# A change to a kernel

A Trainium2 kernel in raw Bass. Each change is traced through the code before it is run; then its result is given, and at the end why.

## The inputs

From the reference program:

~~~python
D_MODEL = 2048
BATCH = 1
SEQ = 256
DEPTH = 1
N_META = 16
BLOCK_Q = 128
D_MIX = D_MODEL
D_ATTN = D_MIX // 2
D_CONV = D_MIX - D_ATTN
ATTN_HEAD_DIM = 128
N_ATTN_HEADS = D_ATTN // ATTN_HEAD_DIM
CONV_GROUP_DIM = 128
N_CONV_GROUPS = D_CONV // CONV_GROUP_DIM
GROUP_DIM = 128
N_GROUPS = D_MIX // GROUP_DIM
CONV_WIDTH = 3
D_FF = -(-8 * D_MODEL // (3 * 256)) * 256
D_IN = 3 * D_ATTN + 3 * D_CONV + N_ATTN_HEADS
EPS = 1e-6
NEG = -1e30
GRID_W = 64
CTX_LEN = 256
MLA_HEADS = 8
MLA_NOPE = 128
MLA_ROPE = 64
MLA_V = 128
MLA_Q_RANK = 512
MLA_KV_RANK = 512
MLA_SCALE = (MLA_NOPE + MLA_ROPE) ** -0.5
ROPE_BASE = 10000.0
NA_HEADS = 4
NA_HEAD_DIM = 128
NA_KH = 8
NA_KW = 16
NA_SCALE = NA_HEAD_DIM ** -0.5
FN_GROUPS = 4
FN_CH = 128
MLA_WIDTH = MLA_HEADS * MLA_V
NA_WIDTH = NA_HEADS * NA_HEAD_DIM
FN_WIDTH = FN_GROUPS * FN_CH
MIX_WIDTH = MLA_WIDTH + NA_WIDTH + FN_WIDTH
IN_SPLITS = (MLA_Q_RANK, MLA_KV_RANK, MLA_ROPE, NA_WIDTH, NA_WIDTH, NA_WIDTH, FN_WIDTH)
def setup_inputs(seed=0):
    out = dict(first_inputs(seed))
    for name, value in second_inputs(seed + 1).items():
        if name != "x":
            out[name + "_2"] = value
    return out
def setup_inputs(seed=0):
    import zlib
    import numpy as np
    out = dict(_drawn_inputs(seed))
    spreads = {}
    factors = {'out_gain': 3.505,
     'norm_ffn': 4.808,
     'final_norm': 2.731,
     'g_attn_2': 8.0,
     'g_ffn_2': 4.315,
     'g_q_2': 8.0,
     'g_kv_2': 8.0,
     'na_rpb_2': 8.0,
     'conv_b_2': 4.97,
     'g_final_2': 2.781}
    for name, (base, spread) in spreads.items():
        noise = np.random.default_rng([zlib.crc32(name.encode()), seed]).standard_normal(out[name].shape)
        drawn = base * np.exp(spread * noise) if base else spread * noise
        out[name] = __import__('jax').numpy.asarray(drawn.astype(out[name].dtype))
    for name, factor in factors.items():
        out[name] = (out[name] * factor).astype(out[name].dtype)
    return out
~~~

## The kernel

This version passes the check below. Parts that the changes do not touch are left out, as marked.

~~~python
from contextlib import ExitStack
import numpy as np
import concourse.bass as bass
from concourse import mybir
F32 = mybir.dt.float32
F32R = mybir.dt.float32r
ALU = mybir.AluOpType
ACT = mybir.ActivationFunctionType
AX_X = mybir.AxisListType.X
P = 128
D = 2048
KT = D // P
NX = 256
NM = 16
N1 = NM + NX
HEADS = 8
F = 5632
FT = F // P
EPS = 1e-6
# ... lines 20 to 25 left out
RING = 4
# ... lines 27 to 38 stand in the diff
    out = []
    for part, its in (("a", 8), ("b", 8), ("c", 6)):
        out.append(Layer("up" + tag + part, its, 2, 4, mod=2 * mod))
        if part == "c":
            out.append(Layer("dn" + tag + part, 2, 4, 3, mod=mod, loop=tag == "1"))
# ... lines 44 to 63 stand in the diff
               ("g_ffn", 16), ("g_final", 16), ("g_q", 4), ("g_kv", 4), ("c", 16), ("c_ctx", 16),
               ("b_mod", MOD_TILES), ("conv1", 24), ("conv2_w0", 88), ("conv2_w1", 88), ("conv2_w2", 88),
               ("conv2_b", 88), ("b_f", 1), ("eps", 1)):
    COLS[_n] = (_o, _w)
# ... lines 68 to 74 stand in the diff
_o = TABS["causal"][0]
for _n, _w in (("swap", P), ("cos", NX), ("sin", NX), ("dft_c", 2 * P), ("dft_l_cos", 2 * NX),
               ("dft_l_sin", 2 * NX), ("na_mask", 64)):
    TABS[_n] = (_o, _w)
    _o += _w
N_TABS = _o
def build(nc, tokens, ctx_tokens, cols_d, tables1_d, tables2_d, wf_d, stream, mod_stream, na_bias_d, w_fnet_d, out):
    stack = ExitStack()
    with stack:
        def sem(name):
            return stack.enter_context(nc.semaphore(name))
# ... lines 86 to 93 left out
        def keep(name, shape, dt=F32):
            offset = top[0]
            top[0] += -(-4 * int(np.prod(shape[1:])) // 64) * 64
            return at(name, shape, dt, offset), offset
        raw, _ = keep("raw", [P, RING, CW])
# ... lines 99 to 114 stand in the diff
        sq = at("sq", [P, 2, 4 * N1], F32, o_work)
        xn = at("xn", [P, 2, 4 * N1], F32, o_work)
        tmp = at("tmp", [P, 4, HW], F32, o_work)
        tot = at("tot", [P, 4, HW], F32, o_work + 4096)
# ... lines 119 to 128 left out
        fl = at("fl", [P, 3, N1], F32, o)
        p1 = at("p1", [P, 2, 2, N1], F32, o_work)
# ... lines 131 to 166 left out
        p2 = at("p2", [P, 2, 2, 2 * NX], F32, o_work)
# ... lines 168 to 170 left out
        ps = stack.enter_context(nc.psum_tensor("ps", [P, 8, 512], F32))
        def col(name, i=0, n=1):
            return cols[:, COLS[name][0] + i:COLS[name][0] + i + n]
        def dcol(name, expr):
            return cols[:, bass.ds(expr + COLS[name][0], 1)]
        def tab(name):
            return tabs[:, TABS[name][0]:TABS[name][0] + TABS[name][1]]
        ident, ones = tab("ident"), tab("ones")
        causal = tab("causal").rearrange("p (a n) -> p a n", a=2)
# ... lines 180 to 182 left out
        tokens_in, tables_in, ctx_in, late_in = sem("tokens_in"), sem("tables_in"), sem("ctx_in"), sem("late_in")
# ... lines 184 to 189 left out
        bank_free = sem("bank_free")
        res_done = sem("res_done")
        wm_full = [sem(f"wm_full{s}") for s in range(2)]
        wm_used = sem("wm_used")
        wm_op = sem("wm_op")
        accf_ready = sem("accf_ready")
        mod_sum = sem("mod_sum")
        mod_done = sem("mod_done")
        gm_done = sem("gm_done")
        sq_ready, sq_used = sem("sq_ready"), sem("sq_used")
        stat_ready, std_ready, rstd_ready = sem("stat_ready"), sem("std_ready"), sem("rstd_ready")
# ... lines 201 to 207 stand in the diff
        rsum_ready, p_ready = sem("rsum_ready"), sem("p_ready")
        pt_psum, pt_ready, o_ready, y_ready = sem("pt_psum"), sem("pt_ready"), sem("o_ready"), sem("y_ready")
# ... lines 210 to 217 left out
        s2_ready, s2_half, max2_ready, nmax2_ready = sem("s2_ready"), sem("s2_half"), sem("max2_ready"), sem("nmax2_ready")
        s2_bias = sem("s2_bias")
        exp2_ready, rsum2_ready, p2_ready = sem("exp2_ready"), sem("rsum2_ready"), sem("p2_ready")
        pt2_psum, pt2_ready, o2_ready = sem("pt2_psum"), sem("pt2_ready"), sem("o2_ready")
        rot_psum, rot_step, rope_ready, krm_zero = sem("rot_psum"), sem("rot_step"), sem("rope_ready"), sem("krm_zero")
        out_done = sem("out_done")
        NORMS = {}
        nb = ns = 0
        for name, n, batches, tiles in (("mix", N1, 4, 4), ("ffn1", NX, 4, 4), ("ctx", NX, 4, 4), ("final1", NX, 4, 4),
                                        ("attn2", NX, 4, 4), ("kv", 2 * NX, 2, 2), ("q", NX, 1, 4),
                                        ("ffn2", NX, 4, 4), ("final2", NX, 4, 4)):
# ... lines 229 to 235 left out
        for ly in LAYERS:
# ... lines 237 to 240 left out
        for ly in LAYERS:
# ... lines 242 to 245 left out
        for ly in LAYERS:
# ... lines 247 to 256 left out
        def ahead(ly, it, hf, j):
            k = ly.base + RING + hf * ly.c + j
            if not ly.loop and k + it * ly.cpi >= N_CHUNKS:
                return None
            if ly.loop:
                return k + it * ly.cpi, k % RING, k // RING + it * (ly.cpi // RING)
# ... lines 263 to 268 stand in the diff
            sp_.dma_start(h[:, :, :], tokens).then_inc(tokens_in, 16)
            sp_.dma_start(cols[:, :], cols_d).then_inc(tables_in, 16)
            sp_.dma_start(tabs[:, 0:N_TABS1], tables1_d).then_inc(tables_in, 16)
            sp_.dma_start(wf[:, :, :], wf_d).then_inc(tables_in, 16)
            def load(v, slot):
                sp_.wait_ge(lo_done, v + 1)
                sp_.dma_start(raw[:, slot, :], stream[bass.ds(v, 1)].rearrange("a p n -> p (a n)"))\
                   .then_inc(raw_full[slot], 16)
            def load_mod(m, slot):
                sp_.wait_ge(wm_used, m + 1)
                sp_.dma_start(wm[:, slot, :], mod_stream[bass.ds(m, 1)].rearrange("a p n -> p (a n)"))\
                   .then_inc(wm_full[slot], 16)
            for v in range(RING):
                load(v, v)
            for ly in LAYERS:
                def body(it, ly=ly):
                    for hf in range(ly.halves):
                        for j in range(ly.c):
# ... lines 287 to 302 stand in the diff
            sp_.wait_ge(x_final, 2 * KT)
            sp_.dma_start(out, hx).then_inc(out_done, 16)
            sp_.wait_ge(out_done, 16)
        @block.scalar
        def _(act):
            def split_hi(v, slot, turn):
                act.wait_ge(raw_full[slot], 16 * (turn + 1))
                act.wait_ge(chunk_used, v + 1)
                act.activation(hi[:, slot, :], raw[:, slot, :], ACT.Copy).then_inc(hi_done, 1)
            def prepare(ly, it, hf):
                for j in range(ly.c):
# ... lines 314 to 319 stand in the diff
                    bank = (2 * hf + t) % 4
                    n = CONCAT[ly.name] + it * ly.tpi + 2 * hf + t
                    if not ly.loop and n >= 4 or ly.loop and CONCAT[ly.name] >= 4:
                        pass
                    act.activation(tmp[:, bank, :], ps[:, bank, NX:2 * NX], ACT.Copy).then_inc(tmp_ready, 1)
            def norm_squares(name, src, ready):
                k, b0, n, batches, tiles = NORMS[name]
# ... lines 327 to 338 left out
            def norm_hi(name, dst, shift=None):
                _, _, n, batches, tiles = NORMS[name]
                for b in range(batches):
                    act.wait_ge(xn_ready, SPLIT[name] + b + 1)
                    src = xn[:, b % 2, 0:tiles * n].rearrange("p (k n) -> p k n", k=tiles)
                    if shift is None:
                        act.activation(dst(b), src, ACT.Copy).then_inc(xs_hi, 1)
                    else:
                        for k in range(tiles):
                            ins = act.activation(dst(b)[:, k, :], src[:, k, :], ACT.Identity,
                                                 bias=shift(b * tiles + k))
                        ins.then_inc(xs_hi, 1)
            act.wait_ge(tables_in, 48)
            act.activation(csilu[:, :], cols[:, COLS["c"][0]:COLS["c"][0] + 2 * KT], ACT.Silu).then_inc(silu_c_done, 1)
            norm_squares("mix", lambda b: h[:, 4 * b:4 * b + 4, :], [(tokens_in, 16)])
            for v in range(RING):
                split_hi(v, v, 0)
# ... lines 356 to 367 stand in the diff
            act.wait_ge(f_dve, 1)
            act.activation(fl[0:HEADS, 1, :], fl[0:HEADS, 0, :], ACT.Abs).then_inc(f_act, 1)
            act.wait_ge(f_act, 1)
            act.activation(fl[0:HEADS, 2, :], fl[0:HEADS, 1, :], ACT.Exp, scale=-1.0).then_inc(f_act, 1)
            act.wait_ge(f_act, 2)
            act.activation(fl[0:HEADS, 1, :], fl[0:HEADS, 2, :], ACT.Ln, bias=1.0).then_inc(f_act, 1)
            for i, bank in enumerate((0, 1, 2, 3, 6, 7)):
                rows = P if i < 4 else N1 - 2 * P
                act.wait_ge(vt_ready, i + 1)
                act.activation(vtok[0:rows, i // 2, 512 * (i % 2):512 * (i % 2) + 512], ps[0:rows, bank, :],
                               ACT.Copy).then_inc(vtok_ready, 1)
            def exps(hd):
                for qt in range(2):
                    u = 2 * hd + qt
# ... lines 382 to 397 stand in the diff
            act.wait_ge(y_ready, HEADS)
# ... lines 399 to 407 left out
            act.activation(std[0:16, 0:NX], ps[0:16, 2, 0:NX], ACT.Sqrt, bias=cols[0:16, COLS["eps"][0]:COLS["eps"][0] + 1],
                           scale=1.0 / P).then_inc(gn_std, 1)
# ... lines 410 to 457 left out
            for g in range(FN_GROUPS):
                act.wait_ge(fn_a, g + 1)
                act.activation(ab[:, g % 2, :, :], ps[:, 4:6, 0:2 * P], ACT.Copy).then_inc(fn_ab, 1)
                act.wait_ge(fn_c, g + 1)
                act.activation(ysb[:, 4 + g, 0, :], ps[:, 7, 0:NX], ACT.Copy).then_inc(y2_hi, 1)
            norm_squares("kv", lambda b: zj[:, 2 * b:2 * b + 2, :], [(bank_free, LY["kr"].tbase + 4)])
            norm_squares("q", lambda b: zx[:, 0:4, :], [(bank_free, LY["vn"].tbase + 4)])
            def attend(first, heads, scale, local):
                def exps2(hd):
                    for qt in range(2):
# ... lines 468 to 483 stand in the diff
                        act.wait_ge(o2_ready, n)
                    for qt in range(2):
# ... lines 486 to 499 stand in the diff
            plain(LY["uk"])
            plain(LY["uv"])
            residual(LY["uq"])
            attend(NA_HEADS, HEADS, MLA_SCALE, False)
# ... lines 504 to 513 left out
        def _(pe):
# ... lines 515 to 560 left out
            def by_token(ly, hf, xs):
# ... lines 562 to 564 left out
                for j in range(ly.c):
                    slot = weights(ly, 0, hf, j)
                    for t, bank in enumerate(banks):
                        for k in range(4):
# ... lines 569 to 571 left out
                            acc_ = ps[:, bank, 0:HW]
                            pe.matmul(acc_, x_hi, hi[:, slot, w], start=kt == 0, stop=False)
                            pe.matmul(acc_, x_lo, hi[:, slot, w], start=False, stop=False)
                            ins = pe.matmul(acc_, x_hi, lo[:, slot, w], start=False, stop=kt == 4 * ly.c - 1)
# ... lines 576 to 586 stand in the diff
                k, b0, n, batches, tiles = NORMS[name]
                if k >= 1:
                    pe.wait_ge(std_ready, k)
                for b in range(batches):
                    pe.wait_ge(sq_ready, b0 + b + 1)
# ... lines 592 to 599 left out
            for b in range(4):
                pe.wait_ge(xn_ready, b + 1)
                for k in range(4):
                    ins = pe.matmul(ps[0:HEADS, 5, 0:N1], wf[:, 4 * b + k, :], xn[:, b % 2, k * N1:k * N1 + N1],
                                    start=b == 0 and k == 0, stop=b == 3 and k == 3)
# ... lines 605 to 617 stand in the diff
                    bank = 2 * kt + g if kt < 2 else 6 + g
                    for k in range(4):
                        ins = pe.transpose(ps[0:rows, bank, k * P:k * P + P],
                                           z[:, 16 + 4 * g + k, kt * P:kt * P + rows], ident)
# ... lines 622 to 639 stand in the diff
                else:
                    pe.wait_ge(pt_ready, hd)
                for qt in range(2):
                    for kt in range(2):
                        pe.transpose(ps[:, 6, kt * NX + qt * P:kt * NX + qt * P + P],
# ... lines 645 to 650 stand in the diff
                for kt in range(3):
                    rows = P if kt < 2 else N1 - 2 * P
# ... lines 653 to 664 stand in the diff
                pe.matmul(ps[0:16, 2, 0:NX], tabs[:, e0:e0 + 16], sq[:, (g // 4) % 2, (g % 4) * NX:(g % 4) * NX + NX],
                          start=g == 0, stop=g == 15).then_inc(gn_stat, 1)
            pe.wait_ge(gn_r, 1)
            for g in range(16):
                if g == 0:
                    pe.wait_ge(y_ready, HEADS)
# ... lines 671 to 739 left out
            def attend(first, heads, score_terms, values, y0):
# ... lines 741 to 753 stand in the diff
                        pe.wait_ge(pt2_ready, n)
                    for qt in range(2):
                        for kt in range(4):
# ... lines 757 to 774 stand in the diff
            pe.wait_ge(y2_ready, FN_GROUPS + NA_HEADS)
# ... lines 776 to 778 left out
            pe.wait_ge(bank_free, LY["uv"].tbase + 4)
# ... lines 780 to 802 left out
        def _(dve):
            def split_lo(v, slot):
# ... lines 805 to 856 stand in the diff
                dve.wait_ge(tmp_ready, CONCAT[ly.name] + it * ly.tpi + 2 * hf + t + 1)
                dve.tensor_tensor(dst, ps[:, bank, 0:NX], tmp[:, bank, :], ALU.add).then_inc(bank_free, 1)
            def whole(ly, it, hf, t):
                return ly.tbase + it * ly.tpi + 2 * hf + t + 5
            def norm_scale(name):
                k, _, n, _, _ = NORMS[name]
                dve.wait_ge(std_ready, k + 1)
                dve.reciprocal(rstd[:, 0:n], std[:, 0:n]).then_inc(rstd_ready, 1)
            def norm_apply(name, src, gain, dst_hi, dst_lo, shift=None, also=None):
                k0, _, n, batches, tiles = NORMS[name]
# ... lines 867 to 898 left out
            dve.memset(att[:, 0, :], 0.0).then_inc(lo_done, RING)
            dve.memset(att[:, 1, :], 0.0).then_inc(chunk_used, RING)
            dve.memset(att[:, 2, :], 0.0).then_inc(bank_free, 4)
# ... lines 902 to 907 stand in the diff
# ... lines 908 to 910 left out
# ... lines 911 to 917 stand in the diff
            dve.wait_ge(f_used, 4)
            dve.tensor_scalar(fl[0:HEADS, 0, :], ps[0:HEADS, 5, 0:N1],
                              cols[0:HEADS, COLS["b_f"][0]:COLS["b_f"][0] + 1], None, ALU.add).then_inc(f_dve, 1)
            dve.wait_ge(f_act, 3)
            dve.wait_ge(f_dve, 1)
            dve.scalar_tensor_tensor(fl[0:HEADS, 2, :], fl[0:HEADS, 0, :], 0.0, fl[0:HEADS, 1, :], ALU.min, ALU.subtract)\
               .then_inc(f_dve, 1)
# ... lines 925 to 934 left out
            def conv_group(g):
# ... lines 936 to 938 left out
                dve.tensor_scalar(dst, z[:, 32 + g, NM - 2:N1 - 2], col("conv1", g), None, ALU.mult).then_inc(conv_step, 1)
# ... lines 940 to 943 left out
                dve.scalar_tensor_tensor(dst, z[:, 32 + g, NM:N1], col("conv1", 16 + g), dst, ALU.mult, ALU.add)\
# ... lines 945 to 963 stand in the diff
                    dve.reciprocal(att[:, 2, u:u + 1], att[:, 1, u:u + 1]).then_inc(rsum_ready, 1)
                for qt in range(2):
                    u = 2 * hd + qt
# ... lines 967 to 972 stand in the diff
# ... lines 973 to 1084 left out
            window = tab("na_mask").rearrange("p (a n) -> p a n", a=1).to_broadcast([P, 32, 64])
# ... lines 1086 to 1104 stand in the diff
                            dve.wait_ge(s2_bias, u + 1)
# ... lines 1106 to 1116 stand in the diff
                        dve.reciprocal(att[:, 2, u % 16:u % 16 + 1], att[:, 1, u % 16:u % 16 + 1]).then_inc(rsum2_ready, 1)
                    for qt in range(2):
                        u = 2 * (first + hd) + qt
                        dve.wait_ge(rsum2_ready, u + 1)
                        dve.tensor_scalar(p2[:, hd % 2, qt, :], p2[:, hd % 2, qt, :], att[:, 2, u % 16:u % 16 + 1], None, ALU.mult)\
                           .then_inc(p2_ready, 1)
                def rest(hd):
                    y = ysb[:, hd] if local else ysa[:, hd]
# ... lines 1125 to 1132 stand in the diff
            norm_scale("kv")
# ... lines 1134 to 1208 left out
def tables():
# ... lines 1210 to 1231 left out
    first = np.clip(w - 8, 0, 48)
    c = np.arange(64)[None, :]
    t["na_mask"] = np.where((c >= first) & (c < first + 16), 0.0, NEG)
# ... lines 1235 to 1242 stand in the diff
    a = {k: np.asarray(v) for k, v in inputs.items()}
    def chunks(w, per=4):
        k, n = w.shape
        width = CW // per
        w = w.reshape(k // (per * P), per, P, n // width, width)
        return w.transpose(3, 0, 2, 1, 4).reshape(-1, P, CW)
    def halves(first, second):
        f, s = chunks(first), chunks(second)
        per = first.shape[0] // (4 * P)
# ... lines 1252 to 1260 left out
    cq, ckv, kr, qn, kn, vn, fn = (w_in2[:, o[i]:o[i + 1]] for i in range(7))
# ... lines 1262 to 1274 left out
    def columns(v):
        return v.reshape(-1, P).T
    conv_w2 = a["conv_w_2"][0]
    b_f = np.zeros((P, 1), np.float32)
    b_f[:HEADS, 0] = a["b_f"][0]
    vectors = {"norm_mix": a["norm_mix"], "out_gain": a["out_gain"], "norm_ffn": a["norm_ffn"],
               "final_norm": a["final_norm"], "g_attn": a["g_attn_2"], "g_ffn": a["g_ffn_2"], "g_final": a["g_final_2"],
               "g_q": a["g_q_2"], "g_kv": a["g_kv_2"], "c": a["c_2"], "c_ctx": a["c_ctx_2"], "b_mod": a["b_mod_2"],
               "conv1": a["conv_w"], "conv2_w0": conv_w2[0], "conv2_w1": conv_w2[1], "conv2_w2": conv_w2[2],
               "conv2_b": a["conv_b_2"]}
    packed = [columns(vectors[n]) if n in vectors else b_f if n == "b_f" else np.full((P, 1), EPS, np.float32)
              for n in COLS]
    rpb = a["na_rpb_2"][0]
    padded = np.zeros((NA_HEADS, 15, 127), np.float32)
    padded[:, :, 48:79] = rpb
    toeplitz = np.stack([padded[:, :, 63 - w:127 - w] for w in range(64)], 2)
    bias = np.stack([toeplitz[:, 7 - r:11 - r] for r in range(4)], 1)
    na_bias = bias.reshape(NA_HEADS, 2, 2, 4, 64, 64).transpose(2, 4, 0, 1, 3, 5).reshape(P, NA_HEADS, 2, NX)
    arrays = {
        "tokens": features(np.concatenate([a["meta"], a["x"][0]], 0)),
        "ctx_tokens": features(a["ctx_2"][0]),
        "cols": np.concatenate(packed, 1),
        "tables1": tables()[0],
# ... lines 1298 to 1304 stand in the diff
    nc = bacc.Bacc("TRN2", target_bir_lowering=False, num_devices=1)
# ... lines 1306 to 1314 left out
~~~

## The check

Each version is built for the chip and then run in the instruction-level simulator with its race detector on. The run must end, and the outputs must be finite and agree with the reference within bounds. A version can fail by a data race, a semaphore race, a deadlock, NaN or inf, wrong values, a read of memory that it has not written, or a refusal by the build. The simulator fills memory that was never written with NaN and refuses most reads of bytes that still belong to an earlier tile.

## Change 1, to the kernel above

~~~diff
--- before.py
+++ after.py
@@ -27,12 +27,16 @@
 CW = 1024
 HW = 256
 MOD_TILES = 6 * D // P
-MOD_GROUPS = MOD_TILES // 2
-CTX_GROUPS = 2 * D // HW
+CTX_TILES = 2 * KT
 class Layer:
     def __init__(self, name, its, halves, c, tiles=2, mod=0, ctx=False, loop=True):
         self.name, self.its, self.halves, self.c, self.tiles = name, its, halves, c, tiles
         self.mod, self.ctx, self.loop = mod, ctx, loop and its > 1
+        self.mtiles = 4 if ctx else 2
+        if ctx:
+            self.mod_at = (0, 1, 3, 5, 7, 9, 11, 12)
+        else:
+            self.mod_at = {0: (), 1: (0, 3, 6, 9), 2: (0, 1, 3, 4)}[mod]
         self.cpi = halves * c
         self.tpi = halves * tiles
 def ffn_layers(tag, mod):
@@ -44,20 +48,22 @@
         else:
             out.append(Layer("dn" + tag + part, 4, 2, 4, mod=2 * mod))
     return out
-LAYERS = ([Layer("in1", 12, 2, 4, mod=2, ctx=True), Layer("out1", 4, 2, 4, mod=2, ctx=True)]
+LAYERS = ([Layer("in1", 6, 4, 4, mod=2, ctx=True), Layer("out1", 2, 4, 4, mod=2, ctx=True)]
           + ffn_layers("1", 1)
           + [Layer("joint", 2, 2, 4), Layer("kr", 1, 1, 2, tiles=1), Layer("xonly", 3, 2, 4),
              Layer("vn", 1, 2, 4, tiles=4), Layer("uk", 1, 4, 1), Layer("uv", 1, 4, 1, tiles=4),
              Layer("uq", 1, 6, 1), Layer("out2", 4, 2, 4)]
           + ffn_layers("2", 0))
-_c = _t = _g = 0
+_c = _t = _g = _m = _mt = 0
 for _l in LAYERS:
-    _l.base, _l.tbase, _l.gbase = _c, _t, _g
+    _l.base, _l.tbase, _l.gbase, _l.mbase, _l.mtbase = _c, _t, _g, _m, _mt
     _c += _l.its * _l.cpi
     _t += _l.its * _l.tpi
     _g += _l.its if _l.mod else 0
-N_CHUNKS = _c
-assert _g == MOD_GROUPS
+    _m += _l.its * len(_l.mod_at)
+    _mt += _l.its * _l.mtiles if _l.mod else 0
+N_CHUNKS, MOD_GROUPS, MOD_CHUNKS = _c, _g, _m
+assert _mt == MOD_TILES
 LY = {_l.name: _l for _l in LAYERS}
 COLS, _o = {}, 0
 for _n, _w in (("norm_mix", 16), ("out_gain", 16), ("norm_ffn", 16), ("final_norm", 16), ("g_attn", 16),
@@ -68,7 +74,7 @@
     _o += _w
 N_COLS = _o
 TABS, _o = {}, 0
-for _n, _w in (("ident", P), ("ones", P), ("causal", 2 * N1), ("e31", 31)):
+for _n, _w in (("ident", P), ("ones", P), ("causal", 2 * N1), ("e31", 31), ("one", 1)):
     TABS[_n] = (_o, _w)
     _o += _w
 N_TABS1 = _o
@@ -99,16 +105,17 @@
         hi, _ = keep("hi", [P, RING, CW], F32R)
         lo, _ = keep("lo", [P, RING, CW], F32R)
         wm, o_wm = keep("wm", [P, 2, CW])
-        acc, o_acc = keep("acc", [P, 2, 2, HW])
-        accf, o_accf = keep("accf", [P, 2, HW])
+        acc, o_acc = keep("acc", [P, 2, 2 * HW])
+        accf, o_accf = keep("accf", [P, 2, 2 * HW])
         h, _ = keep("h", [P, KT, N1])
         cols, _ = keep("cols", [P, N_COLS])
         tabs, _ = keep("tabs", [P, N_TABS])
         mod, _ = keep("mod", [P, MOD_TILES])
-        modx, _ = keep("modx", [P, 2 * CTX_GROUPS])
+        modx, _ = keep("modx", [P, CTX_TILES])
         csilu, _ = keep("csilu", [P, 2 * KT])
         gm, _ = keep("gm", [P, 3, KT])
         att, _ = keep("att", [P, 3, 2 * HEADS])
+        cq, _ = keep("cq", [P, 2, HEADS])
         std, _ = keep("std", [P, 2 * NX])
         rstd, _ = keep("rstd", [P, 2 * NX])
         _, o_work = keep("work_slab", [P, 2, 4, N1])
@@ -201,7 +208,7 @@
         xn_ready, xs_hi, xs_ready = sem("xn_ready"), sem("xs_hi"), sem("xs_ready")
         f_used = sem("f_used")
         x_final = sem("x_final")
-        f_act, f_dve = sem("f_act"), sem("f_dve")
+        f_act, f_dve, cq_psum, cq_ready = sem("f_act"), sem("f_dve"), sem("cq_psum"), sem("cq_ready")
         vt_ready, vtok_ready = sem("vt_ready"), sem("vtok_ready")
         q_scaled = sem("q_scaled")
         s_ready, s_taken, max_ready, exp_ready = sem("s_ready"), sem("s_taken"), sem("max_ready"), sem("exp_ready")
@@ -263,6 +270,8 @@
             return k + it * ly.cpi, (k + it * ly.cpi) % RING, (k + it * ly.cpi) // RING
         def last_chunk(ly, it, hf):
             return ly.base + (hf + 1) * ly.c - 1 + it * ly.cpi
+        def score_bank2(hd, qt):
+            return (4 if hd % 2 == 0 else 2) + qt
         block = stack.enter_context(nc.Block())
         @block.sync
         def _(sp_):
@@ -287,16 +296,16 @@
                             a = ahead(ly, it, hf, j)
                             if a is not None:
                                 load(a[0], a[1])
-                            if j < ly.mod:
-                                m = hf * ly.mod + j
-                                load_mod((ly.gbase * 4 + m) + it * 4, m % 2)
+                            if hf * ly.c + j in ly.mod_at:
+                                m = ly.mod_at.index(hf * ly.c + j)
+                                load_mod(ly.mbase + m + it * len(ly.mod_at), m % 2)
                 run(sp_, ly, body)
                 if ly.name == "out1":
                     sp_.wait_ge(gn_ready, 4)
                     sp_.dma_start(cx[:, :, :], ctx_tokens).then_inc(ctx_in, 16)
                     sp_.dma_start(tabs[:, TABS["swap"][0]:N_TABS], tables2_d).then_inc(late_in, 16)
                 if ly.name == "dn1c":
-                    sp_.wait_ge(wm_used, 4 * MOD_GROUPS + 2)
+                    sp_.wait_ge(wm_used, MOD_CHUNKS + 2)
                     sp_.wait_ge(mod_sum, MOD_GROUPS + 1)
                     sp_.dma_start(na[:, :, :, :], na_bias_d).then_inc(late_in, 16)
                     sp_.dma_start(wfn[:, :, :], w_fnet_d).then_inc(late_in, 16)
@@ -314,6 +323,10 @@
                     a = ahead(ly, it, hf, j)
                     if a is not None:
                         split_hi(*a)
+                    if ly.ctx and hf * ly.c + j == ly.mod_at[-1] + 1:
+                        act.wait_ge(wm_used, ly.mbase + (it + 1) * 8 + 2)
+                        act.wait_ge(mod_sum, ly.gbase + it + 1)
+                        act.activation(accf[:, :, :], acc[:, :, :], ACT.Copy).then_inc(accf_ready, 1)
             def second_halves(ly, it, hf):
                 act.wait_ge(chunk_used, last_chunk(ly, it, hf) + 5)
                 for t in range(2):
@@ -356,12 +369,12 @@
             norm_hi("mix", lambda b: xs1[:, 4 * b:4 * b + 4, 0, :])
             ly = LY["in1"]
             def body(it, ly=ly):
-                for hf in range(2):
+                for hf in range(ly.halves):
                     prepare(ly, it, hf)
                     act.wait_ge(chunk_used, last_chunk(ly, it, hf) + 5)
                     for t in range(2):
-                        act.activation(z[:, bass.ds(it * 4 + 2 * hf + t, 1), :].rearrange("p a n -> p (a n)"),
-                                       ps[:, 2 * hf + t, 0:N1], ACT.Copy).then_inc(bank_free, 1)
+                        act.activation(z[:, bass.ds(it * ly.tpi + 2 * hf + t, 1), :].rearrange("p a n -> p (a n)"),
+                                       ps[:, (2 * hf + t) % 4, 0:N1], ACT.Copy).then_inc(bank_free, 1)
             run(act, ly, body)
             act.wait_ge(bank_free, 48 + 4)
             act.activation(z[:, 0:HEADS, NM:N1], z[:, 0:HEADS, NM:N1], ACT.Copy, scale=SCALE1).then_inc(q_scaled, 1)
@@ -382,16 +395,20 @@
                     act.wait_ge(max_ready, u + 1)
                     act.activation(p1[:, hd % 2, qt, :], p1[:, hd % 2, qt, :], ACT.Exp, bias=att[:, 0, u:u + 1],
                                    accum_out=att[:, 1, u:u + 1]).then_inc(exp_ready, 1)
-            def take_y(hd):
+            def take_pt(hd):
                 act.wait_ge(pt_psum, hd + 1)
                 if hd >= 1:
                     act.wait_ge(o_ready, hd)
                 act.activation(pt1[:, 0:2, :], ps[:, 6, :].rearrange("p (k n) -> p k n", k=2), ACT.Copy)
                 act.activation(pt1[0:NM, 2, :], ps[0:NM, 7, 0:NX], ACT.Copy).then_inc(pt_ready, 1)
+            def take_y(hd):
                 act.wait_ge(o_ready, hd + 1)
                 act.activation(z[:, hd, NM:N1], ps[:, hd % 2, 0:NX], ACT.Copy).then_inc(y_ready, 1)
+            exps(0)
             for hd in range(HEADS):
-                exps(hd)
+                if hd + 1 < HEADS:
+                    exps(hd + 1)
+                take_pt(hd)
                 if hd >= 1:
                     take_y(hd - 1)
             take_y(HEADS - 1)
@@ -468,16 +485,16 @@
                         u = 2 * (first + hd) + qt
                         if local:
                             act.wait_ge(s2_ready, u + 1)
-                            act.activation(p2[:, hd % 2, qt, NX:2 * NX], ps[:, 4 + qt, NX:2 * NX], ACT.Copy,
+                            act.activation(p2[:, hd % 2, qt, NX:2 * NX], ps[:, score_bank2(hd, qt), NX:2 * NX], ACT.Copy,
                                            scale=scale).then_inc(s2_half, 1)
                     for qt in range(2):
                         u = 2 * (first + hd) + qt
                         act.wait_ge(nmax2_ready, u + 1)
-                        src = p2[:, hd % 2, qt, :] if local else ps[:, 4 + qt, :]
+                        src = p2[:, hd % 2, qt, :] if local else ps[:, score_bank2(hd, qt), :]
                         act.activation(p2[:, hd % 2, qt, :], src, ACT.Exp, bias=att[:, 0, u % 16:u % 16 + 1],
                                        scale=1.0 if local else scale,
                                        accum_out=att[:, 1, u % 16:u % 16 + 1]).then_inc(exp2_ready, 1)
-                def take(hd):
+                def take_pt2(hd):
                     n = first + hd
                     act.wait_ge(pt2_psum, n + 1)
                     if n >= 1:
@@ -486,14 +503,18 @@
                         ins = act.activation(pt2[:, :, qt * P:qt * P + P],
                                              ps[:, 6 + qt, :].rearrange("p (k n) -> p k n", k=4), ACT.Copy)
                     ins.then_inc(pt2_ready, 1)
-                    act.wait_ge(o2_ready, n + 1)
+                def take_y2(hd):
+                    act.wait_ge(o2_ready, first + hd + 1)
                     y = ysb[:, hd, 0, :] if local else ysa[:, hd, 0, :]
                     act.activation(y, ps[:, hd % 2, 0:NX], ACT.Copy).then_inc(y2_hi, 1)
+                exps2(0)
                 for hd in range(heads):
-                    exps2(hd)
+                    if hd + 1 < heads:
+                        exps2(hd + 1)
+                    take_pt2(hd)
                     if hd >= 1:
-                        take(hd - 1)
-                take(heads - 1)
+                        take_y2(hd - 1)
+                take_y2(heads - 1)
             attend(0, NA_HEADS, NA_SCALE, True)
             norm_hi("kv", lambda b: ckvs[:, 2 * b:2 * b + 2, 0, :])
             norm_hi("q", lambda b: cqs[:, :, 0, :])
@@ -576,11 +597,11 @@
                     ins.then_inc(chunk_used, 1)
             def mod_group(ly, it):
                 g = ly.gbase + it
-                pe.wait_ge(accf_ready, g + 1)
+                pe.wait_ge(accf_ready, g + 2)
                 pe.wait_ge(mod_done, g + 1)
                 for v in range(2 if ly.ctx else 1):
-                    for t in range(2):
-                        ins = pe.matmul(ps[:, 7, 2 * v + t:2 * v + t + 1], accf[:, v, t * P:t * P + P], ones[:, 0:1],
+                    for t in range(ly.mtiles):
+                        ins = pe.matmul(ps[:, 7, 4 * v + t:4 * v + t + 1], accf[:, v, t * P:t * P + P], tab("one"),
                                         start=True, stop=True)
                 ins.then_inc(mod_sum, 1)
             def norm_stats(name):
@@ -605,13 +626,13 @@
                 ins.then_inc(f_used, 1)
             ly = LY["in1"]
             def body(it, ly=ly):
-                for hf in range(2):
+                for hf in range(ly.halves):
                     triple(ly, it, hf, N1, lambda kt: (xs1[:, kt, 0, :], xs1[:, kt, 1, :]),
                            (lambda j: (xs_ready, j + 1)) if hf == 0 else None)
                 mod_group(ly, it)
             run(pe, ly, body)
-            pe.wait_ge(bank_free, LY["in1"].its * 4 + 4)
-            pe.wait_ge(mod_done, 12 + 1)
+            pe.wait_ge(bank_free, LY["out1"].tbase + 4)
+            pe.wait_ge(mod_done, LY["out1"].gbase + 1)
             for kt in range(3):
                 rows = P if kt < 2 else N1 - 2 * P
                 for g in range(2):
@@ -622,18 +643,27 @@
                     ins.then_inc(vt_ready, 1)
             pe.wait_ge(q_scaled, 1)
             pe.wait_ge(f_dve, 5)
+            for qt in range(2):
+                ins = pe.transpose(ps[:, 5, qt * HEADS:qt * HEADS + HEADS], fl[0:HEADS, 0, NM + qt * P:NM + qt * P + P],
+                                   ident[0:HEADS, 0:HEADS])
+            ins.then_inc(cq_psum, 1)
+            def score_bank(hd, qt):
+                return (4 if hd % 2 == 0 else 2) + qt
             def scores(hd):
                 pick = ident[0:HEADS, hd:hd + 1]
                 for qt in range(2):
                     q0 = NM + qt * P
-                    if hd >= 1:
-                        pe.wait_ge(s_taken, 2 * (hd - 1) + qt + 1)
-                    s = ps[:, 4 + qt, 0:N1]
+                    if hd == 0:
+                        pe.wait_ge(cq_ready, 1)
+                    elif hd == 1:
+                        pe.wait_ge(vtok_ready, 4)
+                    else:
+                        pe.wait_ge(s_taken, 2 * (hd - 2) + qt + 1)
+                    s = ps[:, score_bank(hd, qt), 0:N1]
                     pe.matmul(s, z[:, hd, q0:q0 + P], z[:, 8 + hd, :], start=True, stop=False)
-                    pe.matmul(s, fl[0:HEADS, 0, q0:q0 + P], pick.to_broadcast([HEADS, N1]), start=False, stop=False)
                     pe.matmul(s, pick.to_broadcast([HEADS, P]), fl[0:HEADS, 2, :], start=False, stop=True)\
                       .then_inc(s_ready, 1)
-            def mix(hd):
+            def transposed(hd):
                 pe.wait_ge(p_ready, 2 * hd + 2)
                 if hd == 0:
                     pe.wait_ge(vtok_ready, 6)
@@ -645,6 +675,7 @@
                                      p1[:, hd % 2, qt, kt * P:kt * P + P], ident)
                     ins = pe.transpose(ps[0:NM, 7, qt * P:qt * P + P], p1[:, hd % 2, qt, 2 * P:N1], ident)
                 ins.then_inc(pt_psum, 1)
+            def mix(hd):
                 pe.wait_ge(pt_ready, hd + 1)
                 if hd >= 2:
                     pe.wait_ge(y_ready, hd - 1)
@@ -653,12 +684,16 @@
                     ins = pe.matmul(ps[:, hd % 2, 0:NX], vtok[0:rows, kt, hd * P:hd * P + P], pt1[0:rows, kt, :],
                                     start=kt == 0, stop=kt == 2)
                 ins.then_inc(o_ready, 1)
+            scores(0)
+            scores(1)
             for hd in range(HEADS):
-                scores(hd)
-                if hd >= 1:
-                    mix(hd - 1)
-            mix(HEADS - 1)
+                transposed(hd)
+                if hd + 2 < HEADS:
+                    scores(hd + 2)
+                mix(hd)
             for g in range(16):
+                if g == 0:
+                    pe.wait_ge(s_taken, 2 * HEADS)
                 if g % 4 == 0:
                     pe.wait_ge(gn_sq, g // 4 + 1)
                 e0 = TABS["e31"][0] + 15 - g
@@ -741,13 +776,13 @@
                 def scores2(hd):
                     for qt in range(2):
                         u = 2 * (first + hd) + qt
-                        if hd >= 1:
-                            pe.wait_ge(exp2_ready, u - 1)
+                        if hd >= 2:
+                            pe.wait_ge(exp2_ready, u - 3)
                         terms = score_terms(hd, qt)
                         for i, (q, k) in enumerate(terms):
-                            ins = pe.matmul(ps[:, 4 + qt, :], q, k, start=i == 0, stop=i == len(terms) - 1)
+                            ins = pe.matmul(ps[:, score_bank2(hd, qt), :], q, k, start=i == 0, stop=i == len(terms) - 1)
                         ins.then_inc(s2_ready, 1)
-                def mix2(hd):
+                def transposed2(hd):
                     n = first + hd
                     pe.wait_ge(p2_ready, 2 * n + 2)
                     if n >= 1:
@@ -757,18 +792,21 @@
                             ins = pe.transpose(ps[:, 6 + qt, kt * P:kt * P + P],
                                                p2[:, hd % 2, qt, kt * P:kt * P + P], ident)
                     ins.then_inc(pt2_psum, 1)
-                    pe.wait_ge(pt2_ready, n + 1)
+                def mix2(hd):
+                    pe.wait_ge(pt2_ready, first + hd + 1)
                     if hd >= 2:
                         pe.wait_ge(y2_ready, y0 + hd - 1)
                     for kt in range(4):
                         ins = pe.matmul(ps[:, hd % 2, 0:NX], values[:, kt, hd * P:hd * P + P], pt2[:, kt, :],
                                         start=kt == 0, stop=kt == 3)
                     ins.then_inc(o2_ready, 1)
+                scores2(0)
+                scores2(1)
                 for hd in range(heads):
-                    scores2(hd)
-                    if hd >= 1:
-                        mix2(hd - 1)
-                mix2(heads - 1)
+                    transposed2(hd)
+                    if hd + 2 < heads:
+                        scores2(hd + 2)
+                    mix2(hd)
             pe.wait_ge(std_ready, NORMS["q"][0] + 1)
             pe.wait_ge(y2_ready, FN_GROUPS)
             attend(0, NA_HEADS, lambda hd, qt: [(zx[:, 4 + hd, qt * P:qt * P + P], zj[:, 4 + hd, :])], vn, FN_GROUPS)
@@ -805,52 +843,46 @@
                 dve.wait_ge(hi_done, v + 1)
                 dve.tensor_tensor(lo[:, slot, :], raw[:, slot, :], hi[:, slot, :].bitcast(F32), ALU.subtract)\
                    .then_inc(lo_done, 1)
-            def mod_ops(ly):
-                return 32 * min(ly.gbase, CTX_GROUPS) + 16 * max(ly.gbase - CTX_GROUPS, 0)
             def mod_chunk(ly, it, m):
-                vecs = 2 if ly.ctx else 1
-                turn = ly.gbase * 2 + it * 2 + m // 2
-                dve.wait_ge(wm_full[m % 2], 16 * (turn + 1))
-                first_op = mod_ops(ly) + it * 16 * vecs + m * 4 * vecs
-                for k in range(4):
-                    kt = 4 * m + k
-                    for v in range(vecs):
-                        n = first_op + k * vecs + v
-                        w = wm[:, m % 2, k * HW:k * HW + HW]
-                        a = acc[:, v, k % 2, :]
-                        c = csilu[:, v * KT + kt:v * KT + kt + 1]
-                        if kt < 2:
-                            dve.wait_ge(accf_ready, ly.gbase + 1 + it - 1 + 1) if False else None
-                            ins = dve.tensor_scalar(a, w, c, None, ALU.mult)
+                n = ly.mbase + m + it * len(ly.mod_at)
+                dve.wait_ge(wm_full[m % 2], 16 * ((ly.mbase + m) // 2 + 1 + it * (len(ly.mod_at) // 2)))
+                width = 2 * HW if ly.ctx else HW
+                for i in range(4):
+                    k, v = (i // 2, i % 2) if ly.ctx else (i, 0)
+                    kt = (2 if ly.ctx else 4) * m + k
+                    w = wm[:, m % 2, k * width:k * width + width]
+                    a = acc[:, i % 2, 0:width]
+                    c = csilu[:, v * KT + kt:v * KT + kt + 1]
+                    if m == 0 and i < 2:
+                        dve.wait_ge(accf_ready, ly.gbase + 1 + it)
+                        ins = dve.tensor_scalar(a, w, c, None, ALU.mult)
+                    else:
+                        if i == 1:
+                            dve.wait_ge(wm_used, n + 2)
                         else:
-                            dve.wait_ge(wm_op, n - 2 * vecs + 1)
-                            ins = dve.scalar_tensor_tensor(a, w, c, a, ALU.mult, ALU.add)
-                        ins.then_inc(wm_op, 1)
-                dve.wait_ge(wm_op, first_op + 4 * vecs)
-                dve.sem_inc(wm_used, 1)
+                            dve.wait_ge(wm_op, 3 * n + (0 if i == 0 else i - 1))
+                        ins = dve.scalar_tensor_tensor(a, w, c, a, ALU.mult, ALU.add)
+                    ins.then_inc(wm_used if i == 3 else wm_op, 1)
             def mod_hand_over(ly, it):
-                g = ly.gbase + it
-                dve.wait_ge(mod_sum, g + 1)
-                vecs = 2 if ly.ctx else 1
-                dve.tensor_tensor(accf[:, 0:vecs, :], acc[:, 0:vecs, 0, :], acc[:, 0:vecs, 1, :], ALU.add)\
-                   .then_inc(accf_ready, 1)
+                dve.wait_ge(mod_sum, ly.gbase + it + 1)
+                dve.wait_ge(wm_used, ly.mbase + (it + 1) * 4 + 2)
+                dve.tensor_tensor(accf[:, 0, 0:HW], acc[:, 0, 0:HW], acc[:, 1, 0:HW], ALU.add).then_inc(accf_ready, 1)
             def mod_take(ly, it):
-                g = ly.gbase + it
-                b0 = COLS["b_mod"][0]
-                dve.wait_ge(mod_sum, g + 2)
-                bias = cols[:, bass.ds(2 * g + b0, 2)]
+                n, b0 = ly.mtiles, COLS["b_mod"][0]
+                dve.wait_ge(mod_sum, ly.gbase + it + 2)
+                bias = cols[:, bass.ds(it * n + ly.mtbase + b0, n)]
                 if ly.ctx:
-                    dve.tensor_tensor(modx[:, bass.ds(2 * g, 2)], ps[:, 7, 2:4], bias, ALU.add)
-                dve.tensor_tensor(mod[:, bass.ds(2 * g, 2)], ps[:, 7, 0:2], bias, ALU.add).then_inc(mod_done, 1)
+                    dve.tensor_tensor(modx[:, bass.ds(it * n + ly.mtbase, n)], ps[:, 7, 4:4 + n], bias, ALU.add)
+                dve.tensor_tensor(mod[:, bass.ds(it * n + ly.mtbase, n)], ps[:, 7, 0:n], bias, ALU.add).then_inc(mod_done, 1)
             def prepare(ly, it, hf):
                 for j in range(ly.c):
                     a = ahead(ly, it, hf, j)
                     if a is not None:
                         split_lo(a[0], a[1])
-                    if j < ly.mod:
-                        m = hf * ly.mod + j
+                    if hf * ly.c + j in ly.mod_at:
+                        m = ly.mod_at.index(hf * ly.c + j)
                         mod_chunk(ly, it, m)
-                        if m == 3:
+                        if m == 3 and not ly.ctx:
                             mod_hand_over(ly, it)
             def add_half(ly, it, hf, t, dst, sem_after=True):
                 bank = (2 * hf + t) % 4
@@ -902,6 +934,7 @@
             dve.memset(mod[:, 0:1], 0.0).then_inc(wm_used, 2)
             dve.memset(mod[:, 1:2], 0.0).then_inc(mod_sum, 1)
             dve.memset(mod[:, 2:3], 0.0).then_inc(mod_done, 1)
+            dve.memset(mod[:, 3:4], 0.0).then_inc(accf_ready, 1)
             norm_scale("mix")
             dve.wait_ge(tables_in, 48)
             norm_apply("mix", lambda k: h[:, k, :], lambda k: col("norm_mix", k),
@@ -911,7 +944,7 @@
             dve.wait_ge(silu_c_done, 1)
             ly = LY["in1"]
             def body(it, ly=ly):
-                for hf in range(2):
+                for hf in range(ly.halves):
                     prepare(ly, it, hf)
                 mod_take(ly, it)
             run(dve, ly, body)
@@ -945,19 +978,21 @@
                    .then_inc(conv_step, 1)
                 dve.wait_ge(conv_step, n + 3)
                 dve.tensor_tensor(z[:, 24 + g, NM:N1], dst, z[:, 24 + g, NM:N1], ALU.mult).then_inc(conv_ready, 1)
-            for hd in range(HEADS):
+            dve.wait_ge(cq_psum, 1)
+            dve.tensor_copy(cq[:, :, :], ps[:, 5, 0:2 * HEADS].rearrange("p (a n) -> p a n", a=2)).then_inc(cq_ready, 1)
+            dve.wait_ge(cq_ready, 1)
+            def masked(hd):
                 for qt in range(2):
                     u = 2 * hd + qt
                     dve.wait_ge(s_ready, u + 1)
-                    if hd >= 2:
-                        dve.wait_ge(pt_psum, hd - 1)
-                    dve.tensor_tensor(p1[:, hd % 2, qt, :], ps[:, 4 + qt, 0:N1], causal[:, qt, :], ALU.add)\
-                       .then_inc(s_taken, 1)
+                    dve.scalar_tensor_tensor(p1[:, hd % 2, qt, :], ps[:, (4 if hd % 2 == 0 else 2) + qt, 0:N1],
+                                             cq[:, qt, hd:hd + 1], causal[:, qt, :], ALU.add, ALU.add).then_inc(s_taken, 1)
                 for qt in range(2):
                     u = 2 * hd + qt
                     dve.wait_ge(s_taken, u + 1)
                     dve.tensor_reduce(att[:, 0, u:u + 1], p1[:, hd % 2, qt, :], AX_X, ALU.max, negate=True)\
                        .then_inc(max_ready, 1)
+            def normalised(hd):
                 for qt in range(2):
                     u = 2 * hd + qt
                     dve.wait_ge(exp_ready, u + 1)
@@ -967,6 +1002,11 @@
                     dve.wait_ge(rsum_ready, u + 1)
                     dve.tensor_scalar(p1[:, hd % 2, qt, :], p1[:, hd % 2, qt, :], att[:, 2, u:u + 1], None, ALU.mult)\
                        .then_inc(p_ready, 1)
+            masked(0)
+            for hd in range(HEADS):
+                if hd + 1 < HEADS:
+                    masked(hd + 1)
+                normalised(hd)
                 conv_group(hd)
             dve.wait_ge(gn_std, 1)
             dve.reciprocal(rstd[0:16, 0:NX], std[0:16, 0:NX]).then_inc(gn_r, 1)
@@ -1086,19 +1126,17 @@
             flat = na[:, :, :, :].rearrange("p h q (a n) -> p (h q a) n", n=64)
             dve.tensor_tensor(flat, flat, window, ALU.add).then_inc(na_bias_ready, 1)
             def attend(first, heads, scale, local, y0):
-                def softmax(hd):
+                def peaks(hd):
                     for qt in range(2):
                         u = 2 * (first + hd) + qt
                         dve.wait_ge(s2_ready, u + 1)
                         if local:
-                            if hd >= 2:
-                                dve.wait_ge(pt2_psum, first + hd - 1)
                             dve.wait_ge(s2_half, u + 1)
-                            dve.scalar_tensor_tensor(p2[:, hd % 2, qt, 0:NX], ps[:, 4 + qt, 0:NX], scale,
+                            dve.scalar_tensor_tensor(p2[:, hd % 2, qt, 0:NX], ps[:, score_bank2(hd, qt), 0:NX], scale,
                                                      na[:, hd, qt, :], ALU.mult, ALU.add).then_inc(s2_bias, 1)
                         else:
-                            dve.tensor_reduce(att[:, 2, u % 16:u % 16 + 1], ps[:, 4 + qt, :], AX_X, ALU.max, negate=True)\
-                               .then_inc(max2_ready, 1)
+                            dve.tensor_reduce(att[:, 2, u % 16:u % 16 + 1], ps[:, score_bank2(hd, qt), :], AX_X, ALU.max,
+                                              negate=True).then_inc(max2_ready, 1)
                     for qt in range(2):
                         u = 2 * (first + hd) + qt
                         if local:
@@ -1106,11 +1144,10 @@
                             dve.tensor_reduce(att[:, 0, u % 16:u % 16 + 1], p2[:, hd % 2, qt, :], AX_X, ALU.max, negate=True)\
                                .then_inc(nmax2_ready, 1)
                         else:
-                            if hd >= 2:
-                                dve.wait_ge(pt2_psum, first + hd - 1)
                             dve.wait_ge(max2_ready, 2 * hd + qt + 1)
                             dve.tensor_scalar(att[:, 0, u % 16:u % 16 + 1], att[:, 2, u % 16:u % 16 + 1], scale, None, ALU.mult)\
                                .then_inc(nmax2_ready, 1)
+                def normalised2(hd):
                     for qt in range(2):
                         u = 2 * (first + hd) + qt
                         dve.wait_ge(exp2_ready, u + 1)
@@ -1125,8 +1162,11 @@
                     dve.wait_ge(y2_hi, y0 + hd + 1)
                     dve.tensor_tensor(y[:, 1, :], ps[:, hd % 2, 0:NX], y[:, 0, :].bitcast(F32), ALU.subtract)\
                        .then_inc(y2_ready, 1)
+                peaks(0)
                 for hd in range(heads):
-                    softmax(hd)
+                    if hd + 1 < heads:
+                        peaks(hd + 1)
+                    normalised2(hd)
                     if hd >= 1:
                         rest(hd - 1)
                 rest(heads - 1)
@@ -1235,8 +1275,9 @@
     e = np.zeros((P, 31))
     e[:, 15] = 1.0
     t["e31"] = e
+    t["one"] = np.ones((P, 1))
     names = list(TABS)
-    return tuple(np.concatenate([t[n] for n in part], 1).astype(np.float32) for part in (names[:4], names[4:]))
+    return tuple(np.concatenate([t[n] for n in part], 1).astype(np.float32) for part in (names[:5], names[5:]))
 def kernel(**inputs):
     import concourse.bacc as bacc
     from concourse.bass_utils import run_bass_kernel_spmd
@@ -1298,7 +1339,8 @@
         "tables2": tables()[1],
         "w_forget": w_in[:, 6144:].reshape(KT, P, HEADS).transpose(1, 0, 2),
         "stream": stream,
-        "mod_stream": chunks(a["w_mod_2"][0]),
+        "mod_stream": np.concatenate([chunks(a["w_mod_2"][0][:, :CTX_TILES * P], per=2),
+                                      chunks(a["w_mod_2"][0][:, CTX_TILES * P:])]),
         "na_bias": na_bias,
         "w_fnet": a["w_fnet_2"][0].transpose(1, 0, 2),
     }
~~~

### Trace

1. Hunks in order.
- Layers: `in1` becomes 6 trips × 4 halves, `out1` 2 × 4; `mod_at`, `mtiles`, `mbase`, `mtbase` are new.
- Tables: `one` (1 column) is added after `e31`.
- SBUF: `accf` doubles to [P,2,512], `acc` is reshaped, `modx` has 32 columns, `cq` is new.
- Semaphores: `cq_psum` and `cq_ready` are added, and `accf_ready` is seeded with 1.
- SP: `load_mod` positions come from `mod_at`; the final `wm_used` wait changes.
- ACT: it copies `acc` to `accf` in ctx layers; `exps`/`take_pt`/`take_y` are reordered; attention 2 likewise.
- PE: `mod_group` uses `tab("one")`, bank 7 columns 0..7; the forget-gate query term moves to a transpose in bank 5; scores alternate between banks 4/5 and 2/3.
- DVE: `mod_chunk`, `mod_hand_over` and `mod_take` are rewritten; `masked`/`normalised` and `peaks`/`normalised2` are split.
- Host: `names[:5]`, and `mod_stream` in two widths.

2. Counts. `in1` has 6·16 = 96 chunks and 48 tiles; `out1` has 32 and 16, the same as 12·8/48 and 4·8/16. Mod tiles: ctx 8·4 = 32; FFN groups are 8+8+6+4+4+2 = 32, times 2 is 64; the sum is 96 = `MOD_TILES`, so the assert holds. Mod chunks: 8·8 + 32·4 = 192. Host: 4096 columns with width 512 give 8·8 = 64 chunks of two k-tiles, matching `kt = 2*m + k`; the remaining 8192 columns give 128 chunks. Agreement throughout.

3. Does the `wm` handshake hold? Chunk n is loaded at `wm_used >= n+1` with seed 2, so chunk n-2 has been used. Inside chunk n, `wm_op` rises from 3n to 3n+3. Op i=2 waits 3n+1 (i=0 done), and i=3 waits 3n+2 (i=1 done). In the next chunk, i=0 waits 3(n+1) and covers i=2, while i=1 waits `wm_used >= n+3` and covers i=3. Op i=3 signals without waiting on i=2, so the reader of `acc[:,0]` relies on i=2 finishing no later than i=3. VectorE's queue is strict FIFO by the Trainium skill's page "PSUM — Partial Sum Buffer". That is not a same-engine visibility promise, but the later reader waits on i=3's completion increment. A small doubt remains.

4. Is `acc` overwritten before the copy? Group g begins at `accf_ready >= g+1`; with seed 1, that is every earlier handover. The ctx handover on ACT sits at item 13 and waits `wm_used >= mbase+(it+1)*8+2`; chunk 7 of that trip is placed at item 12. For `in1`, it=0 the target is 10 = 2+8. ACT has already supplied `hi_done` for item 12, so DVE can reach the chunk. `mod_sum >= it+1` for it=1 is 2, from PE's group 0 at the end of the previous trip. PE then waits `accf_ready >= g+2`. No cycle here.

5. `mod_take` reads `ps[:,7,4:8]` and `0:4`, where `mod_group` wrote `4*v+t`. For `out1`, it=1 the destination is 1·4+24 = 28..31, inside 32. V transposes reach bank 7 only after `mod_done >= 7`, six groups plus the seed. Closed by that wait.

6. Attention 1. `scores(0)` writes 4/5 after `cq_ready`, so the bank 5 copy is finished. `scores(1)` writes 2/3 after `vtok_ready >= 4`, the fourth evacuation (bank 3). `scores(hd)` waits `2*(hd-2)+qt+1`; for hd=7, qt=1 that is 12, head 5's second tile. The removed `pt_psum` wait guarded `p1[:, hd%2]`: `masked(2)` waits `s_ready >= 5`, and `scores(2)` is issued after `transposed(0)`; the same skill page states that matmuls start and complete in program order. ACT order for trip 1 is exps(2), take_pt(1), take_y(0); DVE is masked(2), normalised(1); PE is transposed(1), scores(3), mix(1). Masked(2) needs scores(2), issued before mix(0), so progress continues. For the last head, `take_pt(7)` waits `o_ready >= 7` from mix(6). Group statistics in bank 2 wait `s_taken >= 16`.

7. `cq` operand: a [P,1] fp32 SBUF scalar with one PSUM tensor input is legal. Its writer is the `tensor_copy`, followed by `dve.wait_ge(cq_ready, 1)`.

8. Attention 2. `exp2_ready >= u-3` for head hd means head hd-2's exp at that qt is done. `p2` reuse is again covered by PE order through `s2_ready`. What last used banks 2 and 3 before `scores2(1)` is left out.

9. Who owns the bytes of `tab("one")`? Offsets are ident 0..127, ones 128..255, causal 256..799 (2·272 = 544), e31 800..830, one 831. Then `_o = TABS["causal"][0]` restarts at 256: swap 256..383, cos 384..639, sin 640..895. Column 831 is therefore also column 191 of `sin`. `names[5:]` fills it with that sine table.

10. When is column 831 overwritten? After SP's `out1` loop: `sp_.wait_ge(gn_ready, 4)`, then `sp_.dma_start(tabs[:, TABS["swap"][0]:N_TABS], tables2_d).then_inc(late_in, 16)`. The old operand `ones[:, 0:1]` is column 128 and lies outside this DMA; `causal` and `e31` have their last uses before `gn_ready`. The new operand `tab("one")` is read by every `mod_group`, both in `out1` and in all 32 FFN groups.

11. Does anything order the last `out1` group against the DMA? On SP, the last load in the loop waits for the split of `out1`'s chunk 31, done at item 11 of trip 1. The last `load_mod` at item 12 waits only for mod chunk 5. PE's `mod_group(out1, 1)` comes after hf 3 of that trip and after ACT's item 13. No SP wait refers to it: `gn_ready` belongs to the norm before `out1`, and `mod_sum` is first awaited at `dn1c`. The PE read of column 831 and the DMA write are unordered.

12. Could `late_in` protect the next readers? `mod_group` waits only `accf_ready` and `mod_done`, and printed lines show no `late_in` wait on that path. Even an unseen wait would make the FFN groups read sine values instead of 1, corrupting `mod` tiles 32..95. The DMA's completion is announced by its semaphore.

13. Weighing: the counts, handovers and attention pipelines close on the printed lines. The overlaid `one` column does not. Values would also be wrong, but the first thing met is the unordered DMA write of `tabs` against PE's read near the end of `out1`, so a data race is the forecast, with wrong values second.

Verdict before the run: it fails with a data race (chance of passing: 4 in 100).

### Result

The version failed with a data race.

~~~text
RaceCondition: Single-core race (core 0)
READ(tabs_57) without proper synchronization with prior op WRITE(tabs_57) that updates late_in to 16, but this READ only waited on late_in >= 0. The prior op is SDMA packets on HWDGE queue of SP (qSPDynamicHW) engines 0,1,2,3,4,5,6,7,8,9,10,11,12,13,14,15 (#201 on engine 0).
Prior Instruction I-538 :  SP DMACopy out=[dt.float32@tabs_57_set+256:[[2240, 128], [1, 1984]]] in=[dt.float32@in_tables2_set:[[1984, 128], [1, 1984]]] queue=qSPDynamicHW mode=Copy oob_is_err=True cce_op=AluOpType.bypass single_packet=False ant_dge_precooked=True  update:S[late_in]+=16
Current Instruction I-5113 :  PE Matmult wait:S[mod_done]>=R[PE_tmp_5110] out=[dt.float32@ps_set+3584:[[4096, 128], [1, 1]]] in=[dt.float32@tabs_57_set+831:[[2240, 128], [1, 1]], dt.float32@accf_54_set:[[1024, 128], [1, 128]]] start_tensor_calc=True stop_tensor_calc=True tile_size=(128, 128) tile_position=(0, 0) 
~~~

## Trying a fix

Steps 9 to 12 found this fault. The message's `tabs_57_set+831` is `tab("one")`, inside I-538's write of 1984 columns from 256; I-5113, in `mod_group`, reads it with late_in >= 0. Waiting would deliver sines, so the operand needs a 1 outside the overlay: column 128 of `ones`, costing no space.

~~~diff
--- before.py
+++ after.py
@@ -75,5 +75,5 @@
 N_COLS = _o
 TABS, _o = {}, 0
-for _n, _w in (("ident", P), ("ones", P), ("causal", 2 * N1), ("e31", 31), ("one", 1)):
+for _n, _w in (("ident", P), ("ones", P), ("causal", 2 * N1), ("e31", 31)):
     TABS[_n] = (_o, _w)
     _o += _w
@@ -602,5 +602,5 @@
                 for v in range(2 if ly.ctx else 1):
                     for t in range(ly.mtiles):
-                        ins = pe.matmul(ps[:, 7, 4 * v + t:4 * v + t + 1], accf[:, v, t * P:t * P + P], tab("one"),
+                        ins = pe.matmul(ps[:, 7, 4 * v + t:4 * v + t + 1], accf[:, v, t * P:t * P + P], ones[:, 0:1],
                                         start=True, stop=True)
                 ins.then_inc(mod_sum, 1)
@@ -1276,7 +1276,6 @@
     e[:, 15] = 1.0
     t["e31"] = e
-    t["one"] = np.ones((P, 1))
     names = list(TABS)
-    return tuple(np.concatenate([t[n] for n in part], 1).astype(np.float32) for part in (names[:5], names[5:]))
+    return tuple(np.concatenate([t[n] for n in part], 1).astype(np.float32) for part in (names[:4], names[4:]))
 def kernel(**inputs):
     import concourse.bacc as bacc
~~~

Column 128 is loaded with `tables1_d` and lies below 256, where `tables2_d` starts, so neither the race nor the sine values remain. With `one` gone, `names[:4]` again matches the columns up to `N_TABS1`, and `tabs` does not grow. The wider groups and the new order of the heads stay. The main risk is a second fault later in the run: `scores2(1)` now writes banks 2 and 3, whose last readers before each `attend` stand partly on left-out lines. Chance of passing: 72 in 100.

The patched version passed the check.

The patched version passed in the simulator, so column 128 does hold what `mod_group` needs; it was not run on a chip. It cures the fault: the operand now lies outside the later DMA, and no wait was added. Only the separate `one` column of the change is given up, while the wider groups and the new order of the heads stay. The forecast's worry about banks 2 and 3 rested partly on left-out lines, and the pass reports nothing there.

## Why change 1 failed

The rule, from the code and the message: where a later DMA overlays a byte, every read of the old value must be ordered before that DMA, and every read of the new value must be ordered after the DMA's completion. Before the change the `mod_group` operand was `ones[:, 0:1]`, below the restart at `TABS["causal"][0]`, so no order with the second table load was needed. On a chip the FFN groups would multiply by sine values even with a wait on `late_in` (not run).

The trace in hindsight. Steps 9 to 12 decided it and hold against the message. Step 13 places the read "near the end of `out1`"; the message shows the write as the prior op and a register-held `mod_done` wait. Step 10's last uses of `causal` and `e31` rest partly on left-out lines, as does the earlier use of banks 2 and 3 in step 8. The second fault, sine values in place of 1, is absent from the patched version. That version's simulator pass reports no race for the `acc` handover of step 3 or the banks of step 8, and settles neither for a chip.

To carry over. When a constant is added to a table whose region a later DMA reuses, compute its column against that DMA's range and list every reader of the constant that is not ordered before the DMA.
